# A change to a kernel

A Trainium2 kernel in raw Bass. Each change is traced through the code before it is run; then its result is given, and at the end why.

## The inputs

From the reference program:

~~~python
D_MODEL = 1024
BATCH = 1
SEQ = 512
DEPTH = 2
GRID_W = 64
EPS = 1e-6
Q_BLOCK = 128
ROPE_THETA = 10000.0
NEG_INF = -1e30
N_GROUPS = 4
GROUP_WIDTH = D_MODEL // N_GROUPS
MIX_WIDTH = N_GROUPS * GROUP_WIDTH
D_FF = 256 * ((8 * D_MODEL // 3 + 255) // 256)
NA_HEAD_DIM = 64
NA_HEADS = GROUP_WIDTH // NA_HEAD_DIM
NA_KH = 8
NA_KW = 16
MLA_HEADS = 4
MLA_V = GROUP_WIDTH // MLA_HEADS
MLA_NOPE = 64
MLA_ROPE = 32
MLA_Q_RANK = D_MODEL // 4
MLA_KV_RANK = D_MODEL // 8
DIFF_HEADS = 4
DIFF_V = GROUP_WIDTH // DIFF_HEADS
DIFF_QK = DIFF_V // 2
GQA_HEADS = 4
GQA_KV_HEADS = 2
GQA_DIM = GROUP_WIDTH // GQA_HEADS
T5_BUCKETS = 32
T5_MAX_DIST = 128
A_IN = 3 * NA_HEADS * NA_HEAD_DIM
B_IN = MLA_Q_RANK + MLA_KV_RANK + MLA_ROPE
C_IN = 3 * DIFF_HEADS * DIFF_V
D_IN = (GQA_HEADS + 2 * GQA_KV_HEADS) * GQA_DIM
IN_WIDTH = A_IN + B_IN + C_IN + D_IN
IN_SPLITS = [A_IN, A_IN + B_IN, A_IN + B_IN + C_IN]
DEPTH_2 = 1
D_MIX = D_MODEL
D_GROUP = D_MIX // 4
HEAD_DIM = 64
def setup_inputs(seed=0):
    out = dict(first_inputs(seed))
    for name, value in second_inputs(seed + 1).items():
        if name != "x":
            out[name + "_2"] = value
    return out
def setup_inputs(seed=0):
    import zlib
    import numpy as np
    out = dict(_drawn_inputs(seed))
    spreads = {}
    factors = {'na_q_norm': 2.801,
     'na_k_norm': 3.006,
     'mla_q_lat_norm': 3.06,
     'mla_q_norm': 3.273,
     'mla_k_norm': 2.911,
     'diff_q_norm': 3.804,
     'diff_k_norm': 3.815,
     'gqa_q_norm': 3.039,
     'b_forget_2': 46.28,
     'rwkv_w2_2': 8.0,
     'rwkv_a0_2': 4.501,
     'rwkv_a2_2': 4.441,
     'rwkv_ln_g_2': 5.867,
     'rwkv_ln_b_2': 8.0,
     'lru_conv_b_2': 4.053,
     'lru_b_a_2': 64.0,
     'lru_b_x_2': 50.524}
    for name, (base, spread) in spreads.items():
        noise = np.random.default_rng([zlib.crc32(name.encode()), seed]).standard_normal(out[name].shape)
        drawn = base * np.exp(spread * noise) if base else spread * noise
        out[name] = jnp.asarray(drawn.astype(out[name].dtype))
    for name, factor in factors.items():
        out[name] = (out[name] * factor).astype(out[name].dtype)
    return out
~~~

## The kernel

This version passes the check below. Parts that the changes do not touch are left out, as marked.

~~~python
from contextlib import ExitStack
import numpy as np
import concourse.bass as bass
from concourse import mybir
F32 = mybir.dt.float32
F32R = mybir.dt.float32r
ALU = mybir.AluOpType
ACT = mybir.ActivationFunctionType
AX = mybir.AxisListType
P = 128
D = 1024
S = 512
DEPTH = 2
# ... lines 14 to 16 left out
G = D // 4
F = 256 * ((8 * D // 3 + 255) // 256)
KD = D // P
KF = F // P
T = S // P
HEADS = 4
HD = G // HEADS
# ... lines 24 to 72 left out
def attention_pairs():
    tiles = range(T)
# ... lines 75 to 80 left out
    rest, last = diff[2 * T:], list(mla)
# ... lines 82 to 88 left out
MIXERS = ["na", "gqa", "diff", "mla"]
MIX_AT = {"na": 0, "mla": 1, "diff": 2, "gqa": 3}
# ... lines 91 to 149 left out
PAN2_OUT = len(IN2_PANELS)
TOK_V, TOK_FG, TOK_SV, TOK_RG = (j * G for j in range(4))
SG_T = 8
FQ_T, FK_T, SQ_T, SK_T, LX_T, LG_T = 10, 12, 14, 16, 18, 20
# ... lines 154 to 173 left out
N_CHUNK = S // CHUNK
# ... lines 175 to 183 left out
FOX_UNITS = [(pair, i) for pair in range(2) for i in range(T)]
STICK_UNITS = [(pair, kb) for pair in range(2) for kb in reversed(range(T))]
N_FOX, N_STICK = len(FOX_UNITS), len(STICK_UNITS)
TURN2_RWKV, TURN2_FOX = 0, 2 * T
# ... lines 188 to 198 left out
def at_layer(l, per_layer, n):
    return l * per_layer + n
# ... lines 201 to 206 left out
def build_program(nc, A, out):
    ctx = ExitStack()
    with ctx:
# ... lines 210 to 220 left out
        h_hi = sb("h_hi", [P, KD, S], F32R)
# ... lines 222 to 225 left out
        wide = sb("wide", [P, KF * S])
# ... lines 227 to 235 left out
        mixed = sb("mixed", [P, 2, T, G])
# ... lines 237 to 286 left out
        banks = ctx.enter_context(nc.psum_tensor("bank", [P, 8 * S], F32))
        bank = [banks[:, b * S:(b + 1) * S] for b in range(8)]
# ... lines 289 to 326 left out
        hi_ready = [sem(f"hi_ready{s}") for s in range(2)]
# ... lines 328 to 352 left out
        y_hi_ready = sem("y_hi_ready")
        y_split = sem("y_split")
# ... lines 355 to 395 left out
        def tiles(flat, j, n):
            return flat[:, j * S:(j + n) * S].rearrange("p (j s) -> p j s", j=n)
        def tokens(flat, j):
            return flat[:, j * S:(j + 2) * S].rearrange("p (t n) -> p t n", t=T)
        def small(name):
            a, n = SMALL[name]
            return na_flat[:, a:a + n]
# ... lines 403 to 405 left out
        feat2 = tiles(wide, 0, KF)
# ... lines 407 to 412 left out
        fox_p = [spare_hi[:, 0:2], spare_hi[:, 2:4], tiles(work, 12, 2)]
        fox_pT = [spare_lo[:, 0:2], spare_lo[:, 2:4]]
        sb_log = [spare_hi[:, 2:4], spare_lo[:, 2:4]]
        sb_p = [tiles(work, 6, 2), probsT[:, :, :]]
        sb_gated = tiles(work, 2, 2)
        def kept(pair, kb):
            flat, at = ((work, 14 * S), (work, 11 * S))[kb > 0] if pair == 0 else \
                ((probs[:, :, :].rearrange("p j s -> p (j s)"), 0), (wide, FQ_T * S))[kb > 0]
            at += {0: 0, 1: 0, 2: 6 * P, 3: 10 * P}[kb]
            n = S - kb * P
            return flat[:, at:at + 2 * n].rearrange("p (j n) -> p j n", j=2)
        def sb_banks(w):
            pair, kb = STICK_UNITS[w]
            return two_banks(2 * (w % 3))[:, :, 0:S - kb * P]
        lru_xc, lru_r, lru_a = tiles(wide, SQ_T, 2), tiles(wide, SK_T, 2), tiles(wide, FK_T, 2)
        lru_i, lru_t, lru_e = tiles(wide, 0, 2), tiles(wide, 2, 2), lru_xc
        lru_y = tiles(wide, LX_T, 2)
        lru_sp = lam
        rw_r, rw_k, rw_v, rw_lora = rw_raw[:, 0:2], rw_raw[:, 2:4], rw_raw[:, 4:6], rw_raw[:, 6, :]
        shifted = tiles(wide, FQ_T, 2)
        rw_ld, rw_a, rw_kk = (tiles(work, 16 + 2 * j, 2) for j in range(3))
        rw_cum, rw_prev = probs[:, :, :], probsT[:, :, :]
        rw_norm, rw_inv, rw_dec = (tiles(wide, 4 + 2 * j, 2) for j in range(3))
        rw_key = rw_kappa = rw_ld
        rw_beta, rw_alpha = rw_a, rw_kk
# ... lines 438 to 440 left out
        bonus = t5_flat[:, 6 * S + 2 * N_CHUNK:6 * S + 2 * N_CHUNK + T * HEADS].rearrange("p (t h) -> p t h", t=T)
        alpha_tok, beta_tok, kappa_tok, y_tok = (tokens(work, j) for j in (4, 0, 9, 16))
        v_tok, vc_tok = tokens(wide, LX_T), tokens(wide, LG_T)
        pairs_a = [wide[:, (FQ_T + 2 * e) * S:(FQ_T + 2 * e + 2) * S].rearrange("p (a n) -> p a n", a=2) for e in range(2)]
        pairs_r = [tiles(work, 2, 2), tiles(work, 18, 2)]
        inverse, inverse_T = probs, probsT
        level_T, level_U = tiles(wide, SQ_T, 2), tiles(wide, SK_T, 2)
        from_v, w_T, u_tok, sa_tok = tiles(work, 6, 2), level_T, level_U, inverse
        mix_flat = mixed[:, :, :, :].rearrange("p a t n -> p (a t n)")
# ... lines 450 to 469 left out
        fox_probs = sem("fox_probs")
        fox_turned = sem("fox_turned")
        fox_T = sem("fox_T")
        fox_mix = sem("fox_mix")
# ... lines 474 to 476 left out
        turn2 = sem("turn2")
        turn2_copied = sem("turn2_copied")
        sb_scores = sem("sb_scores")
        sb_ln = sem("sb_ln")
        sb_kept = sem("sb_kept")
        sb_logit = sem("sb_logit")
# ... lines 483 to 490 left out
        lru_done = sem("lru_done")
# ... lines 492 to 505 left out
        pairs_done = sem("pairs_done")
        pairs_taken = sem("pairs_taken")
        level_ready = [sem(f"level_ready{e}") for e in range(2)]
# ... lines 509 to 536 left out
        def slot(l, i):
            return at_layer(l, N_PAN, i) % 2
        def used(l, i, more=0):
            return at_layer(l, N_PAN, i) // 2 + more
# ... lines 541 to 552 left out
        def _(sp):
# ... lines 554 to 559 left out
            def take(l, i, more=0):
                sp.wait_ge(split_ready[slot(l, i)], used(l, i, more) + 1)
# ... lines 562 to 567 left out
            def load_down(l, f, i, half, d, more=0):
                take(l, i, more)
                w = w_down[f][l].rearrange("(k p) n -> p k n", p=P)
                for a, b in ((0, KH // 2), (KH // 2, KH)):
                    sp.dma_start(raw[:, slot(l, i), a * P:b * P].rearrange("p (k n) -> p k n", k=b - a),
                                 w[:, half * KH + a:half * KH + b, bass.ds(d * P, P)]).then_inc(raw_loaded[slot(l, i)], 16)
            def load_columns(l, i, w, pieces, k0=0, kn=KD):
# ... lines 575 to 578 left out
                for a, m in pieces:
                    step = kn // 2 if len(pieces) == 1 else kn
                    for k in range(0, kn, step):
                        sp.dma_start(to[:, k:k + step, o:o + m], k_rows(w, l)[:, k0 + k:k0 + k + step, a:a + m])\
                            .then_inc(raw_loaded[slot(l, i)], 16)
# ... lines 584 to 602 left out
            for l in range(DEPTH):
# ... lines 604 to 608 left out
                sp.dma_start(uq, k_rows(A["mla_w_uq"], l)).then_inc(raw_loaded[slot(l, PAN_LAT)], 16)
                sp.dma_start(ukv, A["mla_w_ukv"][l]).then_inc(raw_loaded[slot(l, PAN_LAT)], 16)
# ... lines 611 to 615 left out
            for n, pieces in enumerate(IN2_PANELS):
                if n == 2:
                    sp.wait_ge(x_ready, at_layer(DEPTH - 1, 4, 3))
                    sp.dma_start(cols2[:, :], A["cols2"]).then_inc(small_loaded, 16)
                    sp.dma_start(na_flat[:, 0:N_SMALL_CONST], A["small"]).then_inc(small_loaded, 16)
                    sp.dma_start(small("ln_g"), A["rwkv_ln_g_2"][0].partition_broadcast(P)).then_inc(small_loaded, 16)
                    sp.dma_start(small("ln_b"), A["rwkv_ln_b_2"][0].partition_broadcast(P)).then_inc(small_loaded, 16)
                    sp.dma_start(small("lora_w")[0:RW_LORA], A["rwkv_w2_2"][0]).then_inc(small_loaded, 16)
                    sp.dma_start(small("lora_w")[RW_LORA:2 * RW_LORA], A["rwkv_a2_2"][0]).then_inc(small_loaded, 16)
                    for name, w in (("w_a", "lru_w_a_2"), ("w_x", "lru_w_x_2")):
                        for par in range(2):
                            sp.dma_start(small(name)[par * HD:(par + 1) * HD].rearrange("i (h j) -> i h j", h=2),
                                         A[w][0, par::2].rearrange("h i j -> i h j")).then_inc(small_loaded, 16)
# ... lines 629 to 652 left out
        def _(pe):
# ... lines 654 to 692 left out
            def split(l, i, more=0):
                pe.wait_ge(split_ready[slot(l, i)], used(l, i, more) + 2)
# ... lines 695 to 703 left out
            def first_gate_up():
# ... lines 705 to 710 left out
                product(bank[1][:, :], w_parts(0, KD, P, slice(None), D), h_parts(), KD).then_inc(gate_up_done, 1)
# ... lines 712 to 740 left out
            def project(l):
                for n in range(N_IN):
# ... lines 743 to 749 left out
                    for t in range(T):
# ... lines 751 to 753 left out
                        product(bank[t][:, 0:w], h_parts(slice(t * P, (t + 1) * P), part * KB),
                                w_parts(slot(l, i), KB, w, slice(None)), KB,
                                operand(l, 1) + part * KB if block == 0 and t == 0 else None,
                                begin=(part == 0), end=(part == 1)).then_inc(proj_done, 1)
                        if m == 2:
                            sums_of_squares(norm_at(l, MIX_NORM))
            def turn(l, n):
                kind, t, _ = TURNS[n]
                behind = turn_behind(n)
                if behind is not None:
                    freed, count = turns_freed(behind)
                    pe.wait_ge({"turn": turn_copied, "up": up_copied, "y": y_split}[freed],
# ... lines 766 to 769 left out
                if kind == "up":
                    latents_up(l, b, *divmod(t, 2)).then_inc(turned, 1)
# ... lines 772 to 781 left out
                else:
                    mixer = MIXERS.index(kind[2:])
                    pe.wait_ge(gn_scaled, at_layer(l, len(MIXERS), mixer + 1))
# ... lines 785 to 788 left out
            def latents_up(l, b, t, j):
                if t == 0 and j == 0:
                    pe.wait_ge(raw_loaded[slot(l, PAN_LAT)], (used(l, PAN_LAT) + 1) * 32)
# ... lines 792 to 861 left out
            def mix_out(l):
                early = [2 * MIX_AT[m] + j for m in MIXERS[:-1] for j in range(2)]
                late = [2 * MIX_AT[MIXERS[-1]] + j for j in range(2)]
                def products(d, ks, begin, end):
                    hi, lo = parts(slot(l, PAN_OUT + d * P // PW), KD, PW)
                    cut = slice(d * P % PW, d * P % PW + P)
                    for k in ks:
                        if d < 4:
                            y = MIXERS.index(next(m for m in MIXERS if MIX_AT[m] == k // 2))
                            pe.wait_ge(y_split, at_layer(l, 2 * len(MIXERS), 2 * y + k % 2 + 1))
# ... lines 872 to 896 left out
            def out2_product(d, ks, terms, begin=False, end=False):
                i = slot(DEPTH, PAN2_OUT + d * P // PW)
                hi, lo = parts(i, KD, PW)
                cut = slice(d % 2 * P, (d % 2 + 1) * P)
                for k in ks:
                    for w, h in [((hi, h_hi), (hi, h_lo), (lo, h_hi))[n] for n in terms]:
                        last = pe.matmul(out2_bank(d), w[:, k, cut], h[:, k, :], start=begin and k == ks[0] and h is h_hi and w is hi,
                                         stop=end and k == ks[-1] and w is lo)
                return last
# ... lines 906 to 935 left out
            def turn_tokens(n, parts, b):
                for j, part in enumerate(parts):
                    last = pe.transpose(bank[b][:, j * P:(j + 1) * P], part, ident[:, :])
                last.then_inc(turn2, 1)
# ... lines 940 to 984 left out
            def beside_project(m):
# ... lines 986 to 994 left out
                if m == PE_BESIDE["bonus"]:
                    rwkv_bonus()
            def fox():
                pe.wait_ge(in2_tok, len(IN2_TOK))
                pe.wait_ge(in2_feat, len(IN2_FEAT))
                for step in range(N_FOX + 3):
                    u = step
                    if u < N_FOX:
                        pair, i = FOX_UNITS[u]
                        n, cut = (i + 1) * P, slice(i * P, (i + 1) * P)
                        if u >= 2:
                            pe.wait_ge(fox_probs, 2 * (u - 1))
                        for j in range(2):
                            feat = slice(j * HD, (j + 1) * HD)
                            pe.matmul(bank[2 * (u % 2) + j][:, 0:n], feat2[feat, FQ_T + pair, cut],
                                      feat2[feat, FK_T + pair, 0:n], start=True, stop=False)
# ... lines 1011 to 1016 stand in the diff
                        if u:
                            pe.wait_ge(fox_T, u)
                        for j in range(2):
# ... lines 1020 to 1024 left out
                    if 0 <= u < N_FOX:
# ... lines 1026 to 1030 left out
                            for t in range(i + 1):
                                o, v = j * P + j * HD, TOK_V + pair * P + j * HD
                                last = weigh(bank[6][:, o:o + HD], fox_pT[u % 2][:, j, t * P:(t + 1) * P],
                                             tok2[:, t, v:v + HD], t == 0, t == i)
# ... lines 1035 to 1054 stand in the diff
                        n = S - kb * P
                        pe.wait_ge(sb_kept, w + 1)
                        for j in range(2):
                            pe.matmul(sb_banks(w)[:, j], small("suffix"), kept(pair, kb)[:, j], start=False, stop=True,
                                      skip_group_check=True)
                            for later in range(kb + 1, T):
                                pe.matmul(sb_banks(w)[:, j, (later - kb) * P:n], small("minus"), kept(pair, later)[:, j],
                                          start=False, stop=True, skip_group_check=True)
                            last = pe.matmul(sb_banks(w)[:, j, 0:P], ident[:, :], small("strict_add"), start=False, stop=True,
                                             skip_group_check=True)
                        last.then_inc(sb_logit, 1)
                    w = step - 2
                    if 0 <= w < N_STICK:
                        pair, kb = STICK_UNITS[w]
                        pe.wait_ge(sb_probs, w + 1)
                        if kb == T - 1:
                            if pair:
                                pe.wait_ge(sb_taken, 1)
                            else:
                                pe.wait_ge(fox_taken, N_FOX)
                        for j in range(2):
                            last = pe.matmul(bank[6][j * HD:(j + 1) * HD, kb * P:S],
                                             tok2[:, kb, TOK_SV + pair * P + j * HD:TOK_SV + pair * P + (j + 1) * HD],
# ... lines 1078 to 1085 stand in the diff
                        else:
                            pe.wait_ge(turn2_copied, 2 * T)
                        turn_tokens(TURN2_FOX + j, [mixed[:, 0, i, j * P:(j + 1) * P] for i in range(T)], 7)
            def rwkv_turn(m):
                t, second = divmod(m, 2)
                cut = slice(t * P, (t + 1) * P)
# ... lines 1092 to 1095 left out
                x, y = (rw_beta, rw_kappa) if second else (rw_v, rw_alpha)
                turn_tokens(m, [x[:, 0, cut], x[:, 1, cut], y[:, 0, cut], y[:, 1, cut]], 7)
            def rwkv_pairs(e, right, b):
                for ci in range(2):
                    for pair in range(2):
                        for half in range(2):
                            t0 = (2 * e + ci) * P + half * HD
                            cut, rows_ = slice(t0, t0 + HD), slice(half * HD, (half + 1) * HD)
                            for j, left in enumerate((rw_beta, rw_kappa)):
                                o = j * 2 * P + ci * P + pair * HD
                                for par in range(2):
                                    feat = slice(par * HD, (par + 1) * HD)
                                    last = pe.matmul(bank[b + par][rows_, o:o + HD], left[feat, pair, cut],
                                                     right[par][feat, pair, cut], start=True, stop=True)
                last.then_inc(pairs_done, 1)
            def halves(to, left, right):
                for z, unit in enumerate(UNITS):
                    for half in range(2):
                        rows_ = slice(half * HD, (half + 1) * HD)
                        last = pe.matmul(to[rows_, unit_cut(z)], left(rows_, z, *unit), right(rows_, z, *unit),
                                         start=True, stop=True)
# ... lines 1117 to 1124 stand in the diff
                        .then_inc(level_u[e], 1)
                pe.wait_ge(centred, 1)
                pe.wait_ge(sb_taken, 2)
                for e in range(2):
                    halves(bank[MISC + e],
                           lambda r, z, par, ci, pair: pairs_a[e][r, par, (4 + 2 * ci + pair) * HD:(5 + 2 * ci + pair) * HD],
                           lambda r, z, par, ci, pair: vc_tok[r, 2 * e + ci, unit_cut(2 * pair + par)]).then_inc(fromv_done, 1)
# ... lines 1132 to 1159 left out
            def rwkv_out_values(c):
                e, ci = divmod(c, 2)
                for h in range(HEADS):
                    o, par = 2 * ci + h // 2, h % 2
                    for half in range(2):
                        rows_ = slice(half * HD, (half + 1) * HD)
                        pe.matmul(bank[RW_Y[c % 2]][rows_, unit_cut(h)], pairs_r[e][rows_, par, (4 + o) * HD:(5 + o) * HD],
                                  vc_tok[rows_, c, unit_cut(h)], start=(h == 0), stop=False, skip_group_check=True)
            def rwkv_out(c, h):
                e, ci, pair, par = c // 2, c % 2, h // 2, h % 2
                o, z = 2 * ci + pair, 4 * par + 2 * ci + pair
                sums = []
                for half in range(2):
                    rows_, g = slice(half * HD, (half + 1) * HD), 2 * c + half
                    t0 = g * HD
                    sums.append([(rw_rho[par][:, pair, t0:t0 + HD], states[:, g, unit_cut(pair)]),
                                 (pairs_r[e][rows_, par, unit_cut(o)], sa_tok[rows_, e, unit_cut(z)])])
                for j in range(2):
                    for half in range(2):
                        if j == 0 and 2 * c + half == 0:
                            continue
                        left, right = sums[half][j]
# ... lines 1182 to 1187 stand in the diff
                    e, ci = divmod(c, 2)
                    rows_ = slice(half * HD, (half + 1) * HD)
                    units = [(par, pair, 4 * par + 2 * ci + pair, unit_cut(2 * pair + par)) for pair in range(2) for par in range(2)]
                    if g == 0:
                        pe.wait_ge(wu_ready, 1)
                    else:
# ... lines 1194 to 1196 left out
                        for par, pair, z, _ in units:
                            feat = slice(par * HD, (par + 1) * HD)
                            w = e * S + half * 2 * P + (2 * ci + pair) * HD
                            last = pe.matmul(bank[RW_SA + par][rows_, unit_cut(pair)],
                                             w_T[feat, :, :].rearrange("p e n -> p (e n)")[:, w:w + HD],
                                             states[feat, g, unit_cut(pair)], start=True, stop=True)
                        last.then_inc(sa_done, 1)
                    keep = g + 1 < N_CHUNK
                    for par, pair, z, head in units if keep else []:
                        pe.matmul(bank[g % 2][par * HD:(par + 1) * HD, unit_cut(pair)], kappa_tok[rows_, c, head],
# ... lines 1207 to 1211 left out
                        rwkv_out_values(g)
                    if c:
                        if c > 2 and half == 0:
# ... lines 1215 to 1220 stand in the diff
                            last = pe.matmul(bank[g % 2][par * HD:(par + 1) * HD, unit_cut(pair)], beta_tok[rows_, c, head],
                                             sa_tok[rows_, e, unit_cut(z)], start=False, stop=True, skip_group_check=True)
                        last.then_inc(state_done, 1)
# ... lines 1224 to 1232 left out
                last.then_inc(y_done, 1)
            project2()
            fox()
# ... lines 1236 to 1247 stand in the diff
            split(DEPTH, PAN2_OUT)
            for d in range(2):
                out2_product(d, early, (2,))
            pe.wait_ge(y_split, at_layer(DEPTH, 2 * len(MIXERS), 6))
            for d in range(KD):
                if d < 2:
                    last = out2_product(d, late, (0, 1, 2), end=True)
                else:
                    if d % 2 == 0:
                        split(DEPTH, PAN2_OUT + d // 2)
                    if d >= 4:
                        pe.wait_ge(out2_added, d - 3)
                    last = out2_product(d, range(KD), (0, 1, 2), begin=True, end=True)
# ... lines 1261 to 1276 left out
        def _(act):
            def split(l, i, n, more=0):
                at = slot(l, i)
                act.wait_ge(raw_loaded[at], (used(l, i, more) + 1) * 32)
                act.copy(w_hi[:, at, 0:n], raw[:, at, 0:n]).then_inc(hi_ready[at], 1)
# ... lines 1282 to 1290 left out
            def first_part(first, k, x):
                act.wait_ge(gain_ready, first + k + 1)
                act.copy(h_hi[:, k, :], x).then_inc(h_hi_ready, 1)
# ... lines 1294 to 1310 left out
            def hid_part(g, b, at):
                act.wait_ge(hid_whole, g + 1)
                act.copy(hid_hi_flat[:, at], hid_full[:, b, :]).then_inc(hid_hi_ready, 1)
# ... lines 1314 to 1362 left out
            def project(l):
                norm_root(norm_at(l, MIX_NORM))
                act.drain()
                for n in range(N_IN):
                    block, part = divmod(n, 2)
# ... lines 1368 to 1418 left out
            def turn_copy(l, n):
# ... lines 1420 to 1422 left out
                if kind == "up":
                    a, w = ((MQ_AT, HEADS * QKD), (KV_AT, HEADS * P))[t % 2]
                    act.copy(proj[:, t // 2, a:a + w], whole[:, 0:w]).then_inc(up_copied, 1)
# ... lines 1426 to 1442 left out
            def attention(l):
                act.wait_ge(lam_dots, at_layer(l, 1, 1))
                act.activation(lam[:, 0:2], lam[:, 0:2], ACT.Exp).then_inc(lam_exps, 1)
                for step in range(N_STEPS + 3):
# ... lines 1447 to 1469 left out
                    if step == UP + 2 * T:
                        act.nop().then_inc(hi_ready[slot(l, PAN_LAT)], 1)
# ... lines 1472 to 1474 left out
                    for n, mixer in enumerate(MIXERS):
                        if step == TILE_END[mixer][-1] + GN_ROOT:
                            act.wait_ge(gn_mean, at_layer(l, len(MIXERS), n + 1))
# ... lines 1478 to 1484 left out
            def y_first_part(l, n):
                mixer, j = TURNS[n][0][2:], TURNS[n][1]
                act.wait_ge(turned, at_layer(l, N_TURNED, n + 1))
                act.activation(h_hi[:, 2 * MIX_AT[mixer] + j, :], bank[MISC + turn_bank(n)], ACT.Copy,
                               scale=mix_gain(mixer, j)).then_inc(y_hi_ready, 1)
# ... lines 1490 to 1492 left out
            def first_hi(k):
                act.wait_ge(x_turned, k + 1)
                act.activation(h_hi[:, k, :], bank[k][:, :], ACT.Copy, scale=first_gain[:, k:k + 1]).then_inc(h_hi_ready, 1)
            def first_copy(k):
                act.wait_ge(h_ready, k + 1)
                act.copy(xT[:, k, :], bank[k][:, :]).then_inc(x_copied_act, 1)
# ... lines 1499 to 1503 left out
            act.copy(w_hi[:, 0, 0:D], raw[:, 0, 0:D]).then_inc(first_gate_hi, 1)
# ... lines 1505 to 1509 left out
            act.copy(w_hi[:, 0, D:PAN], raw[:, 0, D:PAN]).then_inc(hi_ready[0], 1)
# ... lines 1511 to 1579 left out
            def lru_first_parts():
                for ct in range(2):
                    act.wait_ge(lru_done, ct + 1)
                    act.copy(h_hi[:, 6 + ct, :], lru_y[:, ct, :]).then_inc(lru_hi, 1)
# ... lines 1584 to 1616 left out
            def fox():
                for step in range(N_FOX + 3):
                    u = step - 2
                    if 0 <= u < N_FOX:
                        n = (FOX_UNITS[u][1] + 1) * P
                        act.wait_ge(fox_turned, u + 1)
                        if u >= 2:
                            act.wait_ge(fox_mix, u - 1)
                        act.copy(fox_pT[u % 2][:, :, 0:n], two_banks(4)[:, :, 0:n]).then_inc(fox_T, 1)
                    u = step
                    if u < N_FOX:
                        n = (FOX_UNITS[u][1] + 1) * P
                        if u >= 3:
                            act.wait_ge(fox_turned, u - 2)
                        for j in range(2):
                            act.wait_ge(fox_max, 2 * u + j + 1)
                            a = 2 * (u % 4) + j
                            act.activation(fox_p[u % 3][:, j, 0:n], bank[2 * (u % 2) + j][:, 0:n], ACT.Exp,
                                           bias=top[:, u % 2, j:j + 1], scale=-1.0,
                                           accum_out=total[:, a:a + 1]).then_inc(fox_probs, 1)
                    m = step - 1
                    if 0 <= m < 2 * T:
                        t, second = divmod(m, 2)
                        x, y = (beta_tok, kappa_tok) if second else (v_tok, alpha_tok)
                        act.wait_ge(turn2, m + 1)
                        act.copy(x[:, t, :], bank[7][:, 0:G])
                        act.copy(y[:, t, :], bank[7][:, G:2 * G]).then_inc(turn2_copied, 1)
            def stick():
                for step in range(N_STICK + 2):
                    w = step
# ... lines 1647 to 1652 stand in the diff
                        act.drain()
                        act.activation(x, x, ACT.Exp, scale=-1.0)
                        act.drain()
                        act.activation(x, x, ACT.Ln, bias=1.0).then_inc(sb_ln, 1)
                    w = step - 1
                    if 0 <= w < N_STICK:
                        act.wait_ge(sb_logit, w + 1)
# ... lines 1660 to 1668 stand in the diff
                    act.copy(h_hi[:, 2 + pair, :], sb_gated[:, pair, :]).then_inc(y_hi_ready, 1)
            def out_first_parts():
                for j in range(2):
                    act.wait_ge(turn2, TURN2_OUT + j + 1)
                    act.copy(h_hi[:, 4 + j, :], bank[MISC + j][:, :]).then_inc(y_hi_ready, 1)
# ... lines 1674 to 1686 left out
            def rwkv():
                for e in range(2):
                    act.wait_ge(fromv_done, e + 1)
                    act.copy(from_v[:, e, :], bank[MISC + e][:, :]).then_inc(fromv_ready, 1)
                for v in range(1, LEVELS):
                    for e in range(2):
                        act.wait_ge(level_u[e], v + 1)
                        act.copy(level_U[:, e, :], bank[LEVEL_U[e]][:, :]).then_inc(level_u_ready[e], 1)
                for e in range(2):
                    act.wait_ge(wu_done, e + 1)
                    act.copy(w_T[:, e, :].rearrange("p (a n) -> p a n", a=2), two_banks(2 * e)[:, :, 0:2 * P])
                    act.copy(u_tok[:, e, :], bank[LEVEL_DT[e]][:, :])
                    act.drain()
                    act.nop().then_inc(wu_ready, 1)
                split(DEPTH, PAN2_OUT, PAN)
                for t in range(T):
                    out_norm(t)
# ... lines 1704 to 1714 stand in the diff
            out_splits(DEPTH, PAN2_OUT, out2_done, 0, None, final_square)
            norm_root(OUT_NORM)
            act.drain()
# ... lines 1718 to 1722 left out
        def _(dve):
# ... lines 1724 to 1731 left out
            def split(l, i, n, more=0):
                at = slot(l, i)
                dve.wait_ge(hi_ready[at], used(l, i, more) + 1)
# ... lines 1735 to 1739 left out
            def second_part(first, k, x):
                dve.wait_ge(h_hi_ready, first + k + 1)
                dve.tensor_tensor(h_lo[:, k, :], x, h_hi[:, k, :].bitcast(F32), ALU.subtract).then_inc(h_ready, 1)
# ... lines 1743 to 1882 left out
            def spread(v, n):
                return v.unsqueeze(2).to_broadcast([P, v.shape[1], n])
            def across(v, n):
                return v.unsqueeze(1).to_broadcast([P, n, v.shape[1]])
# ... lines 1887 to 2004 left out
            def prepare(l, step):
# ... lines 2006 to 2014 left out
                if step == UP + 2 * T + 1:
                    dve.wait_ge(hi_ready[slot(l, PAN_LAT)], used(l, PAN_LAT) + 1)
                    dve.nop().then_inc(split_ready[slot(l, PAN_LAT)], 1)
# ... lines 2018 to 2048 left out
            def take_mixed(l, p):
# ... lines 2050 to 2069 left out
                dve.tensor_tensor(to, both, spread(share[:, a:a + 2], HD), ALU.mult).then_inc(mix_taken, 1)
# ... lines 2071 to 2089 left out
            def y_second_part(l, n):
                mixer, j = TURNS[n][0][2:], TURNS[n][1]
                k = 2 * MIX_AT[mixer] + j
                dve.wait_ge(y_hi_ready, at_layer(l, 2 * len(MIXERS), 2 * MIXERS.index(mixer) + j + 1))
                dve.scalar_tensor_tensor(h_lo[:, k, :], bank[MISC + turn_bank(n)], mix_gain(mixer, j),
                                         h_hi[:, k, :].bitcast(F32), ALU.mult, ALU.subtract).then_inc(y_split, 1)
            def attention(l):
                dve.wait_ge(bias_ready, at_layer(l, 1, 1))
                for step in range(N_STEPS + 3):
# ... lines 2099 to 2118 left out
                    for n, mixer in enumerate(MIXERS):
# ... lines 2120 to 2126 left out
                        if i == 0:
                            dve.wait_ge(gn_root, at_layer(l, len(MIXERS), n + 1))
# ... lines 2129 to 2136 left out
            def mix_out(l):
# ... lines 2138 to 2142 left out
                def part(k):
# ... lines 2144 to 2190 left out
            dve.wait_ge(hi_ready[0], 1)
# ... lines 2192 to 2241 left out
            def turned_part(j, k, b):
                n = {0: 0, 4: 4}[k] + j
                dve.wait_ge(y_hi_ready, at_layer(DEPTH, 2 * len(MIXERS), n + 1))
                dve.tensor_tensor(h_lo[:, k + j, :], bank[b][:, :], h_hi[:, k + j, :].bitcast(F32), ALU.subtract)\
                    .then_inc(y_split, 1)
            def stick_second_part(pair):
                dve.wait_ge(y_hi_ready, at_layer(DEPTH, 2 * len(MIXERS), 2 + pair + 1))
                dve.tensor_tensor(h_lo[:, 2 + pair, :], sb_gated[:, pair, :], h_hi[:, 2 + pair, :].bitcast(F32), ALU.subtract)\
                    .then_inc(y_split, 1)
# ... lines 2251 to 2283 left out
            def lru_scan():
# ... lines 2285 to 2292 left out
                for ct in range(2):
                    dve.tensor_tensor(lru_y[:, ct, :], lru_e[:, ct, :], feat2[:, LG_T + ct, :], ALU.mult).then_inc(lru_done, 1)
            def lru_second_parts():
                for ct in range(2):
                    dve.wait_ge(lru_hi, ct + 1)
                    dve.tensor_tensor(h_lo[:, 6 + ct, :], lru_y[:, ct, :], h_hi[:, 6 + ct, :].bitcast(F32), ALU.subtract)
                dve.drain()
# ... lines 2300 to 2365 left out
            def beside_project(m):
# ... lines 2367 to 2371 left out
                for name, run in (("log_a", lru_log_a), ("room", lru_input_room), ("scan", lru_scan),
                                  ("key_squares", rwkv_key_squares), ("key_least", rwkv_key_least),
                                  ("decay_logs", rwkv_decay_logs), ("forget", forget_sums), ("key", rwkv_keys),
                                  ("beta", rwkv_beta), ("bonus", rwkv_bonus), ("features", rwkv_features),
# ... lines 2376 to 2379 left out
            def fox():
                dve.wait_ge(cum_less_ready, 2)
                for step in range(N_FOX + 4):
                    u = step
                    if u < N_FOX:
                        pair, i = FOX_UNITS[u]
                        n = (i + 1) * P
                        for j in range(2):
                            s = bank[2 * (u % 2) + j][:, 0:n]
                            dve.wait_ge(fox_scores, 2 * u + j + 1)
                            dve.tensor_tensor_reduce(s, s, cum_less[pair][:, j, 0:n], -1.0, 3e38, ALU.add, ALU.min,
                                                     top[:, u % 2, j:j + 1]).then_inc(fox_max, 1)
                    u = step - 3
                    if 0 <= u < N_FOX:
                        pair, i = FOX_UNITS[u]
                        a = 2 * (u % 4)
                        dve.reciprocal(share[:, a:a + 2], total[:, a:a + 2])
                        dve.drain()
                        dve.wait_ge(fox_mix, u + 1)
                        both = bank[6][:, 0:2 * (P + HD)].rearrange("p (j n) -> p j n", j=2)[:, :, 0:HD]
                        to = mixed[:, 0, i, pair * P:(pair + 1) * P].rearrange("p (j n) -> p j n", j=2)
                        dve.tensor_tensor(to, both, spread(share[:, a:a + 2], HD), ALU.mult).then_inc(fox_taken, 1)
            def centre_values():
                dve.wait_ge(turn2_copied, 2 * T)
                v = v_tok.rearrange("p t (h n) -> p (t h) n", h=HEADS)
# ... lines 2405 to 2411 left out
            def gate(y, at):
                dve.drain()
                dve.wait_ge(in2_tok, len(IN2_TOK))
                dve.tensor_tensor(y, y, tok2[:, :, at:at + G], ALU.mult).then_inc(gated, 1)
            def stick():
                for step in range(N_STICK + 2):
                    w = step
                    if w < N_STICK:
                        pair, kb = STICK_UNITS[w]
                        keep = kept(pair, kb)
                        dve.wait_ge(sb_ln, w + 1)
                        dve.scalar_tensor_tensor(keep, sb_banks(w), 0.0, sb_log[w % 2][:, :, 0:S - kb * P], ALU.max, ALU.add)
                        dve.drain()
                        dve.tensor_tensor(keep[:, :, 0:P], keep[:, :, 0:P], across(small("strict_mul"), 2), ALU.mult)\
                            .then_inc(sb_kept, 1)
                    w = step - 2
                    if 0 <= w < N_STICK and STICK_UNITS[w][1] == 0:
                        pair = STICK_UNITS[w][0]
                        dve.wait_ge(gates_ready, 2)
# ... lines 2431 to 2455 stand in the diff
                dve.drain()
                dve.tensor_tensor(y_tok[:, t, :], y_tok[:, t, :], v_tok[:, t, :], ALU.add).then_inc(gated, 1)
            def units_of(x):
                return x.rearrange("p (z t) -> p z t", t=HD)
            def masked(to, b, mask):
                return dve.tensor_tensor(units_of(to), units_of(bank[b][:, :]), across(small(mask), 8), ALU.mult)
            def level(v, e):
                return dve.tensor_tensor(level_T[:, e, :].rearrange("p (a z t) -> p a z t", a=2, z=4),
                                         pairs_a[e][:, :, 0:2 * P].rearrange("p a (z t) -> p a z t", z=4),
                                         small("levels")[:, v * HD:(v + 1) * HD].unsqueeze(1).unsqueeze(1)
# ... lines 2466 to 2480 stand in the diff
                dve.drain()
                for v in range(LEVELS):
                    for e in range(2):
                        dve.wait_ge(level_u[e], v + 1)
                        if v == 0:
                            less(inverse[:, e, :], True, bank[LEVEL_U[e]][:, :])
                        if v + 1 < LEVELS:
                            level(v + 1, e)
# ... lines 2489 to 2494 stand in the diff
                            less(inverse[:, e, :], False, bank[LEVEL_D[e]][:, :])
                        less(inverse_T[:, e, :], False, bank[LEVEL_DT[e]][:, :])
                        dve.drain()
                        dve.nop().then_inc(inverse_ready[e], 1)
                    if v in (2, 4):
                        e = v // 2 - 1
                        dve.wait_ge(pairs_done, 3 + e)
                        for par in range(2):
                            last = masked(pairs_r[e][:, par, :], MISC + par, "incl_T")
                        last.then_inc(pairs_taken, 1)
            def rwkv_states():
                for g in range(N_CHUNK):
                    c, half = divmod(g, 2)
                    e, ci = divmod(c, 2)
                    rows_ = slice(half * HD, (half + 1) * HD)
# ... lines 2510 to 2538 left out
                split(DEPTH, PAN2_OUT, PAN)
                out_gate(T - 1)
            dve.wait_ge(small_loaded, 16 * 10)
# ... lines 2542 to 2550 stand in the diff
            for j in range(2):
                turned_part(j, 4, MISC + j)
            project_out(DEPTH, PAN2_OUT, out2_done, out2_added, 0, final_tile)
# ... lines 2554 to 2561 left out
def small_tables():
# ... lines 2563 to 2565 left out
    feat = np.arange(G)
    sel = (feat[:, None] // HD == np.arange(HEADS)[None, :]).reshape(2, P, HEADS).transpose(1, 0, 2).reshape(P, -1)
    parts = {"levels": np.concatenate(levels, 1), "strict_T": s < t, "incl_T": s <= t, "eye": s == t,
# ... lines 2569 to 2641 left out
~~~

## The check

Each version is built for the chip and then run in the instruction-level simulator with its race detector on. The run must end, and the outputs must be finite and agree with the reference within bounds. A version can fail by a data race, a semaphore race, a deadlock, NaN or inf, wrong values, a read of memory that it has not written, or a refusal by the build. The simulator fills memory that was never written with NaN and refuses most reads of bytes that still belong to an earlier tile.

## Change 1, to the kernel above

~~~diff
--- before.py
+++ after.py
@@ -1011,6 +1011,9 @@
                         for j in range(2):
                             pe.matmul(bank[2 * (u % 2) + j][:, cut], ident[:, :], small("causal_add"),
                                       start=False, stop=True).then_inc(fox_scores, 1)
+                    if step in (N_FOX, N_FOX + 1):
+                        pe.wait_ge(fox_probs, 2 * (step - 1))
+                        stick_scores(step - N_FOX)
                     u = step - 2
                     if 0 <= u < N_FOX:
                         pe.wait_ge(fox_probs, 2 * (u + 1))
@@ -1035,20 +1038,22 @@
                         last.then_inc(fox_mix, 1)
                     if 0 <= step - 1 < 2 * T:
                         rwkv_turn(step - 1)
+            def stick_scores(w):
+                pair, kb = STICK_UNITS[w]
+                for j in range(2):
+                    feat = slice(j * HD, (j + 1) * HD)
+                    last = pe.matmul(sb_banks(w)[:, j], feat2[feat, SK_T + pair, kb * P:(kb + 1) * P],
+                                     feat2[feat, SQ_T + pair, kb * P:S], start=True, stop=True)
+                last.then_inc(sb_scores, 1)
             def stick():
                 for step in range(N_STICK + 2):
                     w = step
-                    if w < N_STICK:
-                        pair, kb = STICK_UNITS[w]
+                    if 2 <= w < N_STICK:
                         if w >= 3:
                             pe.wait_ge(sb_probs, w - 2)
                         if w == 2:
                             pe.wait_ge(fox_T, N_FOX)
-                        for j in range(2):
-                            feat = slice(j * HD, (j + 1) * HD)
-                            last = pe.matmul(sb_banks(w)[:, j], feat2[feat, SK_T + pair, kb * P:(kb + 1) * P],
-                                             feat2[feat, SQ_T + pair, kb * P:S], start=True, stop=True)
-                        last.then_inc(sb_scores, 1)
+                        stick_scores(w)
                     w = step - 1
                     if 0 <= w < N_STICK:
                         pair, kb = STICK_UNITS[w]
@@ -1078,8 +1083,10 @@
                                              sb_p[w % 2][:, j, 0:S - kb * P], start=(kb == T - 1), stop=(kb == 0),
                                              skip_group_check=True)
                         last.then_inc(sb_mix, 1)
-                    if step in (1, 2):
-                        j = step - 1
+                    if step == N_STICK - 1:
+                        rwkv_pairs(0, (rw_alpha, rw_alpha), 4)
+                    if step in (2, 3):
+                        j = step - 2
                         pe.wait_ge(gated, 1)
                         if j:
                             pe.wait_ge(y_split, at_layer(DEPTH, 2 * len(MIXERS), 1))
@@ -1117,8 +1124,7 @@
                 return last
             def rwkv_inverses():
                 pe.wait_ge(tok_copied, 1)
-                for e in range(2):
-                    rwkv_pairs(e, (rw_alpha, rw_alpha), 2 * e)
+                rwkv_pairs(1, (rw_alpha, rw_alpha), 2)
                 for e in range(2):
                     pe.wait_ge(level_ready[e], 1)
                     halves(bank[LEVEL_U[e]], lambda r, z, *_: level_T[r, e, unit_cut(z)], lambda r, *_: ident[r, r])\
@@ -1182,6 +1188,7 @@
                         last = pe.matmul(bank[RW_Y[c % 2]][half * HD:(half + 1) * HD, unit_cut(h)], left, right,
                                          start=False, stop=(j == 1), skip_group_check=True)
                 return last
+            early, late = [0, 1, 2, 3, 6, 7], [4, 5]
             def rwkv_states():
                 for g in range(N_CHUNK):
                     c, half = divmod(g, 2)
@@ -1215,6 +1222,12 @@
                             pe.wait_ge(y_ready, c - 2)
                             rwkv_out_values(c - 1)
                         rwkv_out(c - 1, 2 * half)
+                    if g == 2:
+                        pe.wait_ge(y_split, at_layer(DEPTH, 2 * len(MIXERS), 4))
+                        pe.wait_ge(hi_ready[slot(DEPTH, PAN2_OUT)], used(DEPTH, PAN2_OUT) + 1)
+                    if g >= 2:
+                        d, k = divmod(2 * (g - 2), len(early))
+                        out2_product(d, early[k:k + 2], (0, 1), begin=(k == 0))
                     if keep:
                         pe.wait_ge(sa_ready, g + 1)
                         for par, pair, z, head in units:
@@ -1236,12 +1249,6 @@
             stick()
             rwkv_inverses()
             rwkv_states()
-            early, late = [0, 1, 2, 3, 6, 7], [4, 5]
-            pe.wait_ge(lru_done, 2)
-            pe.wait_ge(y_split, at_layer(DEPTH, 2 * len(MIXERS), 4))
-            pe.wait_ge(hi_ready[slot(DEPTH, PAN2_OUT)], used(DEPTH, PAN2_OUT) + 1)
-            for d in range(2):
-                out2_product(d, early, (0, 1), begin=True)
             pe.wait_ge(gated, 1 + T)
             for j in range(2):
                 turn_tokens(TURN2_OUT + j, [y_tok[:, i, j * P:(j + 1) * P] for i in range(T)], MISC + j)
@@ -1647,6 +1654,8 @@
                     if w < N_STICK:
                         x = sb_log[w % 2][:, :, 0:S - STICK_UNITS[w][1] * P]
                         act.wait_ge(sb_scores, w + 1)
+                        if w == 1:
+                            act.wait_ge(fox_mix, N_FOX)
                         if w >= 2:
                             act.wait_ge(sb_kept, w - 1)
                         act.activation(x, sb_banks(w), ACT.Abs)
@@ -1660,9 +1669,9 @@
                         if w >= 2:
                             act.wait_ge(sb_mix, w - 1)
                         act.activation(sb_p[w % 2][:, :, 0:S - STICK_UNITS[w][1] * P], sb_banks(w), ACT.Exp).then_inc(sb_probs, 1)
-                    if step in (1, 2):
-                        act.wait_ge(turn2, TURN2_FOX + step)
-                        act.copy(h_hi[:, step - 1, :], bank[7][:, :]).then_inc(y_hi_ready, 1)
+                    if step in (2, 3):
+                        act.wait_ge(turn2, TURN2_FOX + step - 1)
+                        act.copy(h_hi[:, step - 2, :], bank[7][:, :]).then_inc(y_hi_ready, 1)
             def stick_first_parts():
                 for pair in range(2):
                     act.wait_ge(sb_taken, pair + 1)
@@ -1704,11 +1713,11 @@
                 split(DEPTH, PAN2_OUT + 1, PAN)
             act.wait_ge(small_loaded, 16 * 10)
             project2()
-            lru_first_parts()
             fox()
             stick()
             act.drain()
             act.nop().then_inc(tok_copied, 1)
+            lru_first_parts()
             stick_first_parts()
             rwkv()
             out_first_parts()
@@ -2431,25 +2440,31 @@
                         dve.wait_ge(sb_mix, w + 1)
                         dve.tensor_tensor(sb_gated[:, pair, :], bank[6][:, :], feat2[:, SG_T + pair, :], ALU.mult)\
                             .then_inc(sb_taken, 1)
-                    if step in (1, 2):
-                        turned_part(step - 1, 0, 7)
+                    if step == 0:
+                        gate(mixed[:, 0], TOK_FG)
+                    if step in (2, 3):
+                        turned_part(step - 2, 0, 7)
                     if step == 4:
                         centre_values()
+                    if step in range(4, 8):
+                        dve.drain()
+                        out_room(step - 4)
                     if step == N_STICK:
-                        dve.drain()
-                        out_room()
+                        dve.wait_ge(sb_logit, N_STICK)
+                        first_level(0, 4)
             def heads_of(x):
                 return x.rearrange("p (h n) -> p h n", h=HEADS)
-            def out_room():
+            def out_room(part):
                 v = v_tok.rearrange("p t (h n) -> p (t h) n", h=HEADS)
                 gate_ = tok2[:, :, TOK_RG:TOK_RG + G]
-                dve.tensor_tensor(v, v, spread(bonus.rearrange("p t h -> p (t h)"), HD), ALU.mult)
-                dve.drain()
-                dve.tensor_tensor(v_tok, v_tok, across(small("ln_b"), T), ALU.add)
-                dve.drain()
-                dve.tensor_tensor(v_tok, v_tok, gate_, ALU.mult)
-                dve.drain()
-                dve.tensor_tensor(gate_, gate_, across(small("ln_g"), T), ALU.mult)
+                if part == 0:
+                    dve.tensor_tensor(v, v, spread(bonus.rearrange("p t h -> p (t h)"), HD), ALU.mult)
+                elif part == 1:
+                    dve.tensor_tensor(v_tok, v_tok, across(small("ln_b"), T), ALU.add)
+                elif part == 2:
+                    dve.tensor_tensor(v_tok, v_tok, gate_, ALU.mult)
+                else:
+                    dve.tensor_tensor(gate_, gate_, across(small("ln_g"), T), ALU.mult)
             def out_gate(t):
                 dve.wait_ge(y_ready, t + 1)
                 dve.tensor_tensor(y_tok[:, t, :], y_tok[:, t, :], tok2[:, t, TOK_RG:TOK_RG + G], ALU.mult)
@@ -2466,15 +2481,14 @@
                                          .to_broadcast([P, 2, 4, HD]), ALU.mult)
             def less(to, one, x):
                 dve.tensor_tensor(units_of(to), across(small("eye"), 8) if one else units_of(to), units_of(x), ALU.subtract)
+            def first_level(e, b):
+                dve.wait_ge(pairs_done, e + 1)
+                for par in range(2):
+                    masked(pairs_a[e][:, par, :], b + par, "strict_T")
+                dve.drain()
+                level(0, e).then_inc(level_ready[e], 1)
             def rwkv_inverses():
-                for e in range(2):
-                    dve.wait_ge(pairs_done, e + 1)
-                    for par in range(2):
-                        masked(pairs_a[e][:, par, :], 2 * e + par, "strict_T")
-                    dve.drain()
-                    level(0, e).then_inc(level_ready[e], 1)
-                for pair in range(2):
-                    stick_second_part(pair)
+                first_level(1, 2)
                 dve.drain()
                 for e in range(2):
                     less(inverse_T[:, e, :], True, level_T[:, e, :])
@@ -2489,6 +2503,11 @@
                         if v == 0:
                             dve.drain()
                             dve.nop().then_inc(inverse_ready[e], 1)
+                    if v == 1:
+                        lru_second_parts()
+                    if v == 3:
+                        for pair in range(2):
+                            stick_second_part(pair)
                     for e in range(2 if v else 0):
                         dve.wait_ge(level_done[e], v)
                         if v < LEVELS - 1:
@@ -2542,9 +2561,7 @@
             norm_root(norm_at(DEPTH - 1, NEXT_NORM), spread_at(DEPTH - 1, NEXT_NORM), DEPTH - 1)
             project2()
             dve.wait_ge(in2_done, N_IN2)
-            lru_second_parts()
             fox()
-            gate(mixed[:, 0], TOK_FG)
             stick()
             rwkv_inverses()
             rwkv_states()
~~~

### Trace

1. The diff in order.
 - PE `fox`: at steps 8 and 9, waits on `fox_probs` and `stick_scores(0)`, `stick_scores(1)` into banks 0-1 and 2-3.
 - PE `stick`: scores start at w = 2; `rwkv_pairs(0, ..., 4)` runs at step 7 into banks 4-5; the fox turns move to steps 2 and 3.
 - PE `rwkv_inverses`: only pairs of e = 1, into banks 2-3.
 - PE `rwkv_states`: early out products are spread over g = 2..7; the block after it goes, with `lru_done`, `y_split` and `hi_ready` waits.
 - ACT `stick`: `fox_mix` wait at w = 1; copies of `h_hi[0..1]` at steps 2, 3.
 - ACT main: `lru_first_parts()` moves from before `fox()` to after `stick()`.
 - DVE `stick`: gate at step 0, turned parts at steps 2, 3, `out_room` in four parts at steps 4-7, `first_level(0, 4)` at step 8.
 - DVE `rwkv_inverses`: `first_level(1, 2)`, `lru_second_parts` at v = 1, stick second parts at v = 3.
 - DVE main: `lru_second_parts()` and the gate leave their old places.

2. Early scores. N_FOX = 8. At step 8 the wait is `fox_probs` >= 14: units 0..6 are exponentiated, and unit 6 held banks 0-1. At step 9 it is 16, and unit 7 held banks 2-3. `sb_banks(0)` is banks 0-1 and `sb_banks(1)` banks 2-3. The SQ and SK features lie behind `in2_feat`, waited on at the top of `fox`. Both targets are free.

3. Is `sb_log[0]` (`spare_hi[:, 2:4]`) still in use? It is `fox_p[1]`, the home of unit 7 (7 % 3 = 1). ACT's own fox loop at step 9 takes `fox_turned` >= 8 before it enters `stick`, so the transposes have read it. `sb_log[1]` is `fox_pT[1]`, read by the mix of unit 7; the new `act.wait_ge(fox_mix, N_FOX)` at w = 1 covers that.

4. Scores in `stick`: w = 2 uses banks 4-5 after `fox_T` 8; w = 3 waits for `sb_probs` 1 and reuses banks 0-1; w = 7 waits for 5, so unit 4 has left banks 2-3. At PE step 7 the mix of w = 5 waits for `sb_probs` 6, so unit 5 has left banks 4-5 before `rwkv_pairs(0, ..., 4)` writes there. Beta, kappa and alpha (work tiles 18, 16, 20) do not meet `kept(0, *)`, which ends at tile 16. The pair operands stand.

5. `first_level(0, 4)` writes `pairs_a[0]` (wide FQ_T and FQ_T+1) and `level_T[:, 0]` (SQ_T). `kept(1, kb > 0)` spans 12P = 3S from FQ_T; its last reader is the logit of w = 7. `sb_logit` >= 8 comes after that matmul and after all score reads. DVE waits there at step 8; PE gives the logit at its step 8 from `sb_kept` 8, raised at DVE step 7. No cycle arises.

6. The fox turns. PE step 2 waits `gated` 1, raised at DVE step 0. PE step 3 waits for the first `y_split`, raised at DVE step 2 after `y_hi_ready` 1, which ACT raises at its step 2 after `turn2`. DVE's `sb_kept` 3 at step 2 precedes its turned part, so PE's logit of w = 2 is served too. The chain moves forward. `out_room` drains before each part; part 0 follows `centre_values`, with a drain between.

7. `rwkv_pairs(1, ..., 2)` waits `tok_copied`, raised by ACT after the exponential of w = 7 in banks 2-3. `pairs_done` reads 1, then 2, matching `e + 1`. `level_ready[0]` guards the DVE reads of banks 4-5 before the level products.

8. Out products: g = 2..7 gives 2(g-2) = 0, 2, 4, 6, 8, 10, so (d, k) = (0,0), (0,2), (0,4), (1,0), (1,2), (1,4). `begin` is true once per d, and all six tiles are covered. The values of `out2_bank`, `RW_SA` and `RW_Y` are left out, so whether these banks are free during `rwkv_states` cannot be settled. Dropping `lru_done` leaves `h_hi[6..7]` and `h_lo[6..7]` ordered by `y_split`: the stick second parts at v = 3 follow `lru_second_parts` and its drain at v = 1, and that one waits `lru_hi`.

9. Moved read of `lru_y`: who last wrote those bytes? The definition is `lru_y = tiles(wide, LX_T, 2)`, flat elements LX_T*S to (LX_T+2)*S. The other is `v_tok, vc_tok = tokens(wide, LX_T), ...`, and `tokens` takes `flat[:, j * S:(j + 2) * S]`: the same 1024 elements of every partition. ACT's `fox`, for m = 0, 2, 4, 6, runs `act.copy(x[:, t, :], bank[7][:, 0:G])` with x = `v_tok`, for t = 0..3: 4 x 256 = 1024 elements, the whole of `lru_y`.

10. Before the change, ACT read `lru_y` ahead of `fox()`, and DVE's second part ran with its drain before DVE's fox. ACT's copy for m = 0 sits at its step 1 after `fox_max` 3 and 4, so both reads were finished. After the change ACT runs `fox()`, overwrites all of `lru_y`, runs `stick()`, and only then copies `lru_y` into `h_hi[:, 6 + ct, :]`. Does any printed line save the LRU result elsewhere? `lru_scan` writes its gated result only to `lru_y`, and its consumers are the two moved functions.

11. What is read instead? `v_tok` after `centre_values` and `out_room` parts 0-2: finite values scaled by bonus, biased and gated. DVE's part 2 at step 6 precedes its `sb_kept` 8, which through `sb_logit` 8 precedes ACT's late read; the later DVE read sees the same bytes. So neither read is unordered, and hi plus lo reconstruct the wrong tensor consistently. The products with k = 6, 7 feed it into every output tile, a quarter of the mixing width.

12. Could a wait hang first? `lru_hi` is raised by ACT after `stick`, which needs nothing from DVE's `rwkv_inverses`; DVE waits at v = 1. ACT then waits `sb_taken` and `fromv_done`, neither of which needs v = 1. Lines just after the drain in `lru_second_parts` and inside `rwkv_turn` are left out; the printed ordering through `fox_max` was enough without a further wait.

13. Ranking: the overwritten `lru_y` is certain on every schedule and yields finite wrong numbers. The unseen out banks leave a lesser chance of a race. The forecast is wrong values, from the LRU group being replaced by the RWKV value tokens.

Verdict before the run: it gives wrong values (chance of passing: 4 in 100).

### Result

The version failed with a data race.

~~~text
RaceCondition: Single-core race (core 0)
READ(work_56) without proper synchronization with prior op WRITE(work_56) which is DVE instruction #1966, but this READ is only synchronized with DVE instructions through #1965.
Prior Instruction I-15610 : DVE TensorTensor wait:S[pairs_done]>=3 out=[dt.float32@work_56_set+1024:[[11264, 128], [1, 512]]] in=[dt.float32@bank_set+3072:[[4096, 128], [1, 512]], dt.float32@na_bias_61_set+448:[[3584, 128], [0, 8], [1, 64]]] op=AluOpType.mult 
Current Instruction I-15617 : DVE TensorTensor wait:S[y_hi_ready]>=19 out=[dt.float32r@h_lo_51_set+1024:[[4096, 128], [1, 512]]] in=[dt.float32@work_56_set+1024:[[11264, 128], [1, 512]], dt.float32@h_hi_50_set+1024:[[4096, 128], [1, 512]]] op=AluOpType.subtract  update:S[y_split]++1
~~~

## Trying a fix

The read is `stick_second_part(0)`: `sb_gated[:, 0, :]` starts at work element 1024, and `y_hi_ready` 19 is 16 + 2 + 1. The prior write is `masked(pairs_r[0][:, par, :], ...)` at v = 2, from bank 6 after `pairs_done` 3. Both names are `tiles(work, 2, 2)`. The change's `if v == 3` line puts the read after the write, so a drain would only order wrong data. The read must precede v = 2; v = 1 keeps it beside the inverses, and `y_hi_ready` covers ACT's read. The same slip, found in trace steps 9 and 10, hits `lru_y`: ACT's fox copies overwrite it as `v_tok`. Both LRU calls must return before their engines' `fox()`; DVE's `fox_max` then holds ACT's copies until the second parts have drained.

~~~diff
--- before.py
+++ after.py
@@ -1714,9 +1714,9 @@
             act.wait_ge(small_loaded, 16 * 10)
             project2()
+            lru_first_parts()
             fox()
             stick()
             act.drain()
             act.nop().then_inc(tok_copied, 1)
-            lru_first_parts()
             stick_first_parts()
             rwkv()
@@ -2505,6 +2505,4 @@
                             dve.nop().then_inc(inverse_ready[e], 1)
                     if v == 1:
-                        lru_second_parts()
-                    if v == 3:
                         for pair in range(2):
                             stick_second_part(pair)
@@ -2562,4 +2560,5 @@
             project2()
             dve.wait_ge(in2_done, N_IN2)
+            lru_second_parts()
             fox()
             stick()
~~~

At v = 1 the stick parts still read `sb_gated`; `pairs_r[0]` overwrites it later on the same engine. ACT raises `y_hi_ready` 20 before `rwkv()`, so no wait cycle arises, and `y_split` keeps its counts. The LRU calls regain their passing order. The remaining risk is in `rwkv_states`: the out products now run there, and their banks, in left-out lines, may collide with the state, `RW_SA` or `RW_Y` banks. A pass is more likely than not. Chance of passing: 77 in 100.

The patched version passed the check.

The pass confirms the three hunks together and shows no clash over the out banks; no hunk was run alone, and the patched version was not run on a chip. Moving the stick read cures the race, but the late LRU parts are given up. Two uses of "must" are too strong: "must precede v = 2" needs, with these bytes, the read only ahead of `masked` in that trip, with a wait or an explicit drain between, and "must return before" ignores that `lru_y` could be given other bytes.

## Why change 1 failed

Scratch bytes may be reused only after their last reader. Before change 1, both stick second parts ran ahead of the level loop, with a drain right behind them; that order and the drain on DVE protected the gated values.

A chip would compute wrong values too. The VectorE skill page denies that the pipeline flush makes a same-engine read-after-write safe, and by the code even a fully landed write leaves the low part as pair products minus `h_hi`. This was not run on a chip.

The trace in hindsight. Step 8 left the gap. The order that it states holds, but it used "the stick second parts at v = 3" only as an ordering aid for `h_lo[6..7]`, and did not ask whether their own source still held its data. Step 1 had listed the move, but no step asked who writes `sb_gated` between its old reader and the new one. The printed alias and `if v in (2, 4)` answered that.

Steps 9 to 11 found a separate fault that the printed code supports. No run shows it alone: the race came first, and the patched version mends both at once. Step 13 made the false forecast: it put wrong values first, without having checked the other moved read, and the check stopped at that read's race. The lesser doubt in steps 8 and 13, over the out banks, did not show in the patched version.

To carry over. When a change moves a read later among phases that reuse scratch memory, list every alias of its source bytes and every write to them between the old and new place, on the reader's own engine too. Do this for each moved read, even after one fault is found.
